# A change to a kernel

A Trainium2 kernel in raw Bass. Each change is traced through the code before it is run; then its result is given, and at the end why.

## The inputs

From the reference program:

~~~python
D_MODEL = 1024
BATCH = 1
SEQ = 512
DEPTH = 4
CHUNK = 64
N_META = 16
N_MIXERS = 3
N_POOL_LAYERS = (DEPTH + 2) // 3
N_DIFF_LAYERS = (DEPTH + 1) // 3
N_CONV_LAYERS = DEPTH // 3
POOL_WINDOWS = (2, 4, 8, 16)
POOL_GROUP = D_MODEL // len(POOL_WINDOWS)
DA_HEADS = 8
DA_HEAD_DIM = D_MODEL // (2 * DA_HEADS)
Q_BLOCK = 128
REL_BUCKETS = 32
REL_MAX_DIST = 128
CONV_WIDTH = 31
FFN_HIDDEN = ((8 * D_MODEL + 3 * 256 - 1) // (3 * 256)) * 256
RMS_EPS = 1e-6
LN_EPS = 1e-5
SUBLN_EPS = 1e-5
kernel_name = 'hybrid_pool_diffattn_conformer_trunk'
_drawn_inputs = setup_inputs
def setup_inputs(seed: int = 0) -> dict:
    key = jax.random.key(seed)
    ks = jax.random.split(key, 32)
    D, F = D_MODEL, FFN_HIDDEN
    return {
        'x': _normal(ks[0], (BATCH, SEQ, D), 1.0),
        'meta_tokens': _normal(ks[1], (N_META, D), 1.0),
        'norm_mix_g': 1.0 + _normal(ks[2], (DEPTH, D), 0.05),
        'norm_ffn_g': 1.0 + _normal(ks[3], (DEPTH, D), 0.05),
        'final_norm_g': 1.0 + _normal(ks[4], (D,), 0.05),
        'rel_bias_table': _normal(ks[5], (REL_BUCKETS, DA_HEADS), 0.5),
        'pool_w': _normal(ks[6], (N_POOL_LAYERS, len(POOL_WINDOWS), POOL_GROUP, POOL_GROUP), POOL_GROUP ** -0.5),
        'pool_b': _normal(ks[7], (N_POOL_LAYERS, D), 0.02),
        'pool_scale': 0.5 + _normal(ks[8], (N_POOL_LAYERS, D), 0.05),
        'attn_w_qkv': _normal(ks[9], (N_DIFF_LAYERS, D, 3 * D), D ** -0.5),
        'attn_w_o': _normal(ks[10], (N_DIFF_LAYERS, D, D), D ** -0.5),
        'attn_lambda_q1': _normal(ks[11], (N_DIFF_LAYERS, DA_HEAD_DIM), 0.1),
        'attn_lambda_k1': _normal(ks[12], (N_DIFF_LAYERS, DA_HEAD_DIM), 0.1),
        'attn_lambda_q2': _normal(ks[13], (N_DIFF_LAYERS, DA_HEAD_DIM), 0.1),
        'attn_lambda_k2': _normal(ks[14], (N_DIFF_LAYERS, DA_HEAD_DIM), 0.1),
        'attn_subln_g': 1.0 + _normal(ks[15], (N_DIFF_LAYERS, 2 * DA_HEAD_DIM), 0.05),
        'conv_w_in': _normal(ks[16], (N_CONV_LAYERS, D, 2 * D), D ** -0.5),
        'conv_b_in': _normal(ks[17], (N_CONV_LAYERS, 2 * D), 0.02),
        'conv_dw_w': _normal(ks[18], (N_CONV_LAYERS, CONV_WIDTH, D), CONV_WIDTH ** -0.5),
        'conv_dw_b': _normal(ks[19], (N_CONV_LAYERS, D), 0.02),
        'conv_ln_g': 1.0 + _normal(ks[20], (N_CONV_LAYERS, D), 0.05),
        'conv_ln_b': _normal(ks[21], (N_CONV_LAYERS, D), 0.02),
        'conv_w_out': _normal(ks[22], (N_CONV_LAYERS, D, D), D ** -0.5),
        'conv_b_out': _normal(ks[23], (N_CONV_LAYERS, D), 0.02),
        'ffn_w_gate': _normal(ks[24], (DEPTH, D, F), D ** -0.5),
        'ffn_w_up': _normal(ks[25], (DEPTH, D, F), D ** -0.5),
        'ffn_w_down': _normal(ks[26], (DEPTH, F, D), F ** -0.5),
    }
def setup_inputs(seed=0):
    import zlib
    import numpy as np
    out = dict(_drawn_inputs(seed))
    spreads = {}
    factors = {'conv_b_in': 6.062, 'conv_dw_b': 3.624, 'conv_ln_b': 6.416, 'conv_b_out': 4.35}
    for name, (base, spread) in spreads.items():
        noise = np.random.default_rng([zlib.crc32(name.encode()), seed]).standard_normal(out[name].shape)
        drawn = base * np.exp(spread * noise) if base else spread * noise
        out[name] = __import__('jax').numpy.asarray(drawn.astype(out[name].dtype))
    for name, factor in factors.items():
        out[name] = (out[name] * factor).astype(out[name].dtype)
    return out
~~~

## The kernel

This version passes the check below. Parts that the changes do not touch are left out, as marked.

~~~python
import math
from contextlib import ExitStack
import numpy as np
import concourse.bass as bass
from concourse import mybir
F32 = mybir.dt.float32
F32R = mybir.dt.float32r
I32 = mybir.dt.int32
ALU = mybir.AluOpType
ACT = mybir.ActivationFunctionType
ds = bass.ds
P = 128
D = 1024
SEQ = 512
META = 16
TOK = META + SEQ
HALF = TOK // 2
NB = D // P
PAIRS = NB // 2
# ... lines 20 to 25 left out
TAPS = 31
TENSOR_TAPS = 13
UPAD = TAPS - 1
WINDOWS = (2, 4, 8, 16)
EDGE = max(WINDOWS)
# ... lines 31 to 38 stand in the diff
FIRST0 = BAND0 + CUT - OVER + WIDE
LOW0 = FIRST0 + CUT
BANDS = LOW0 + EDGE
QT = SEQ // P
RMS_EPS, LN_EPS, SUBLN_EPS = 1e-6, 1e-5, 1e-5
LAM_INIT = 0.8 - 0.6 * math.exp(-0.3 * 1)
SLOT = 1024
# ... lines 46 to 52 left out
SUB = SLOT // 2
# ... lines 54 to 62 left out
(ROW_MIX, ROW_FFN, ROW_POOL_B, ROW_POOL_S, ROW_CONV_IN, ROW_DW, ROW_DWB, ROW_LNG, ROW_LNB,
 ROW_CONV_OUT, ROW_SUBLN) = 0, 4, 8, 10, 12, 14, 45, 46, 47, 48, 49
ROWS = 50
(R_POOL0, R_FFN0, R_ATTN, R_FFN1, R_CONV, R_LN, R_FFN2, R_POOL3, R_FFN3, R_FINAL) = range(10)
# ... lines 67 to 72 stand in the diff
def t5_bucket(rel):
    half, exact = BUCKETS // 2, BUCKETS // 4
# ... lines 75 to 94 left out
    for layer in range(4):
        if layer in (0, 3):
# ... lines 97 to 117 left out
class Memory:
    def __init__(self, nc, ctx):
# ... lines 120 to 122 left out
        ctx.enter_context(nc.sbuf_tensor("arena", [P, words], F32))
# ... lines 124 to 126 left out
        self.y_hi = new("y_hi", [P, NB * TOK], F32R)
# ... lines 128 to 131 left out
        self.ident = new("ident", [P, P])
        self.ones = new("ones", [P, P])
        self.vec = new("vec", [P, NB * ROWS])
# ... lines 135 to 140 stand in the diff
        self.tok_i = new("tok_i", [P, 8], I32)
        self.lam_s = new("lam_s", [P, 8])
        self.neg_lam = self.lam_s[:, 4:5]
        self.sub_gain = self.lam_s[:, 5:6]
# ... lines 145 to 147 left out
        self.z_hi = new("z_hi", [P, TILES, D], F32R)
# ... lines 149 to 151 left out
        self.x_square = new("x_square", [P, NB * TOK])
        self.lam_rows = new("lam_rows", [P, 4, HEAD_DIM])
        self.lam_prod = new("lam_prod", [P, HEAD_DIM])
        self.table = new("table", [HEADS, BUCKETS])
        self.rel = new("rel", [HEADS, REL_PITCH])
        self.vec_rows = new("vec_rows", [ROWS, D])
        self.x_rows = new("x_rows", [P, TILES, D])
# ... lines 159 to 222 left out
        self.cv_square = new("cv_square", [P, NB * TOK])
# ... lines 224 to 233 left out
        new = Placer(nc, y_at, end)
        self.out_rows = new("out_rows", [P, QT, D])
# ... lines 236 to 242 stand in the diff
        self.rel_once_out = sem("rel_once_out")
        self.rel_out = sem("rel_out")
# ... lines 245 to 248 left out
        self.vec_ready = sem("vec_ready")
# ... lines 250 to 255 stand in the diff
        self.lo_ready = sem("lo_ready")
        self.tile_used = sem("tile_used")
        self.h_ready = sem("h_ready")
        self.sumsq_ready = sem("sumsq_ready")
# ... lines 260 to 292 left out
        self.turned = sem("turned")
# ... lines 294 to 303 left out
        self.square_ready = sem("square_ready")
# ... lines 305 to 339 left out
def wait(eng, sem, value):
    if not (isinstance(value, int) and value <= 0):
        eng.wait_ge(sem, value)
# ... lines 343 to 349 stand in the diff
    if isinstance(h, int) and h == 1:
# ... lines 351 to 363 left out
def trunk(nc, a, out):
    cols, first = plan()
    tiles = len(cols)
    ctx = ExitStack()
# ... lines 368 to 373 stand in the diff
        bands_dram = nc.dram_tensor("bands_scratch", [P, 4, BANDS], F32, kind="Internal").ap()
        rel_dram = nc.dram_tensor("rel_scratch", [HEADS, P, REL_PITCH], F32, kind="Internal").ap()
        def vec_col(row, block):
            return m.vec[:, ds(block * ROWS + row, 1)]
        def blk(t, d, t0=0, n=TOK):
            return t[:, ds(d * TOK + t0, n)]
        def halves(ap, half=HALF):
            return ap if half == SEQ else ap.rearrange("p (b n) -> p b n", b=2)
# ... lines 382 to 386 left out
        def raw_of(kind, c0, c1):
            at = 2 * SLOT * (kind == "up")
# ... lines 389 to 403 left out
            return 2 * pair_of(layer, q) + (kind == "up")
# ... lines 405 to 415 stand in the diff
                              (ROW_LNB, "conv_ln_b"), (ROW_CONV_OUT, "conv_b_out")):
                n = a[name].shape[0]
# ... lines 418 to 424 stand in the diff
                sp.dma_start(m.w_raw[:, slot, at_col:at_col + width].rearrange("p (k c) -> p k c", k=src.shape[1]),
                             src).then_inc(raw_in[slot], 16)
            def free(off, i, per):
                if off >= SLOTS:
                    sp.wait_ge(s.lo_ready, off + i * per - SLOTS + 1)
# ... lines 430 to 450 left out
            def load_ffn(layer):
                wg, wu, wd = (a[name][layer] for name in ("ffn_w_gate", "ffn_w_up", "ffn_w_down"))
                part0, down0 = first[f"part{layer}"], first[f"down{layer}"]
                def load_product_pair(i, q):
                    f0 = HEAD_F + 2 * q
                    for slot, (w, f) in enumerate(((wg, f0 + 1), (wg, f0), (wu, f0 + 1), (wu, f0))):
                        if q in (0, 2 * MID_PARTS):
                            sp.wait_ge(s.lo_ready, i * 4 + (part0 + 2 * q + slot + 1))
                        else:
                            sp.wait_ge(s.op_lo, i * 12 + 3 * (2 * pair_of(layer, q) - 1 + slot // 2))
                        load(slot, 0, 4, columns(w, 0, D, i * (4 * P) + f * P), 0, SLOT)
                def load_part(i, j):
                    for c in range(4):
                        if j == 0:
                            free(part0 + c, 0, 4)
                        else:
                            sp.wait_ge(s.op_lo, i * 12 + 3 * (2 * pair_of(layer, 2 * j) - 1 + c // 2))
# ... lines 468 to 477 left out
                for d in range(NB):
                    if d < 4:
                        sp.wait_ge(s.op_lo, 3 * (2 * pair_of(layer, FFN_PAIRS) - 1 + d // 2))
# ... lines 481 to 484 left out
            for n, name in enumerate(("attn_lambda_q1", "attn_lambda_k1", "attn_lambda_q2", "attn_lambda_k2")):
                sp.dma_start(m.lam_rows[:, n, :], a[name].to_broadcast([P, HEAD_DIM])).then_inc(s.lam_in, 16)
            with nc.allow_non_contiguous_dma(reason="256 values, once"):
                sp.dma_start(m.table[:, :], a["rel_bias_table"].rearrange("b h -> h b")).then_inc(s.table_in, 16)
# ... lines 489 to 503 left out
            sp.wait_ge(s.tile_used, tiles)
            sp.dma_start(m.gain_rows[:, :], a["final_norm_g"].rearrange("(o n) -> o n", o=1).to_broadcast([P, D]))\
                .then_inc(s.gain_in, 16)
            for i in range(QT):
                sp.wait_ge(s.out_ready, i + 1)
                sp.dma_start(out[0, i * P:(i + 1) * P, :], m.out_rows[:, i, :]).then_inc(s.out_done, 16)
            sp.wait_ge(s.out_done, 16 * QT)
        @block.gpsimd
        def _(pool):
            pool.memset(m.vec_rows[:, :], 0.0).then_inc(s.vec_zeroed, 1)
# ... lines 514 to 540 left out
            diagonal = m.ident[:, :].rearrange("p (o c) -> p o c", o=1).to_broadcast([P, 4, P])
            for at in (BAND0, FIRST0):
                t = m.bands_raw[:, :, at:at + P]
                e = pool.tensor_tensor(t, t, diagonal, ALU.subtract)
            e.then_inc(s.band_built, 1)
            def sum_squares(r, hn):
                wait(pool, s.token_sums, r)
                wait(pool, s.rstd_sums, spreads(r))
                if r not in SUMS_OF_SQUARES:
# ... lines 550 to 566 stand in the diff
                last = pool.tensor_copy(m.rel[:, i0:i0 + n], m.table[:, b:b + 1].to_broadcast([HEADS, n]))
            pool.drain().then_inc(s.rel_ready, 1)
            sum_squares(R_FFN0, H_POOL0)
            sum_squares(R_ATTN, H_FFN0)
# ... lines 571 to 609 left out
            with pool.Fori(0, NB - 1) as d:
                pool.wait_ge(s.cv_ready, d + 1)
                pool.tensor_tensor(m.cv_sum[:, :], m.cv_sum[:, :], blk(m.cv, d), ALU.add).then_inc(s.cv_summed, 1)
# ... lines 613 to 621 left out
        def _(pe):
# ... lines 623 to 631 left out
            def sum_tokens(r, starts=(0, 128, 256, 384, TOK - P), bank=7):
                pe.wait_ge(s.sumsq_ready, NB * (pool_sums(r) + 1))
# ... lines 634 to 640 left out
            def sum_squares(r, square, between=None):
                nth = SUMS_OF_PAIRS.index(r)
                for j in range(PAIRS):
                    if between and j > 0:
                        between()
                    pe.wait_ge(s.square_pairs, PAIRS * nth + j + 1)
# ... lines 647 to 656 left out
            def pool_layer(name, which, r, yn, hn):
                t0 = first[name]
                def rows_times_weights(i):
# ... lines 660 to 663 left out
                    if i == 4:
                        pe.wait_ge(s.z_ready, TILES * which + 1)
                    for g in range(4):
                        if i == 0:
                            pe.wait_ge(s.lo_ready, t0 + g + 1)
                            pe.wait_ge(s.y_ready, NB * yn + 2 * g + 2)
                        out = ps[0:rows, base + g // 2, (g % 2) * 256:(g % 2 + 1) * 256]
                        for k in range(2):
                            at = (2 * g + k) * TOK + TILE_STARTS[i]
# ... lines 673 to 679 left out
                pe.wait_ge(s.h_ready, NB * hn)
# ... lines 681 to 691 left out
            def windows(d, which, hn):
                g, base = d // 2, 4 + 2 * (d % 2)
                low, high = ps[:, base, CUT:512], ps[:, base + 1, 0:WIDE]
                def z_of(i):
                    if d == 0 and i in (0, TILES - 1):
                        pe.wait_ge(s.z_ready, TILES * which + max(i + 1, TILES - 1))
                    return [t[0:TILE_ROWS[i], i, d * P:(d + 1) * P] for t in (m.z_hi, m.z_lo)]
                if d >= 2:
                    pe.wait_ge(s.h_ready, NB * hn + d - 1)
                hi, lo = z_of(0)
# ... lines 702 to 708 stand in the diff
                        mm = pe.matmul(out[:, c0:c1], z, m.bands[0:TILE_ROWS[i], g, at:at + c1 - c0],
                                       start=i == 2 and n == 0, stop=i in (1, 4) and n == 1)
                mm.then_inc(s.pooled, 1)
            def convolve(c, par):
                pe.wait_ge(s.taps_ready, c + 1)
                pe.wait_ge(s.u_lo_ready, c + 1)
                for tap in range(TENSOR_TAPS):
                    for n, (w, u) in enumerate(((m.tap_hi, m.u_hi), (m.tap_hi, m.u_lo), (m.tap_lo, m.u_hi))):
# ... lines 717 to 721 left out
            def pair_layer(name, n, e0, r, yn, hn, t0, half, conv=False, pooled=None):
                tile0 = first[name]
                def head_by_blocks():
                    if pooled is None:
                        pe.wait_ge(s.h_ready, NB * hn + 4)
# ... lines 727 to 730 left out
                    for k in range(NB):
                        pe.wait_ge(s.y_ready, NB * yn + k + 1)
# ... lines 733 to 740 left out
                def pairs(i, head, pars=range(2)):
                    for par in pars:
# ... lines 743 to 745 left out
                        elif head:
                            pe.wait_ge(s.h_ready, NB * hn + 7 + par)
                        else:
                            pe.wait_ge(s.pairs_read, i * 2 + (e0 + par - 1))
                        for c in range(2):
# ... lines 751 to 758 left out
                            for k in range(NB):
                                if head and par == 0 and c == 0:
                                    pe.wait_ge(s.y_ready, NB * yn + k + 1)
# ... lines 762 to 764 left out
                            if head and par == 0:
                                if c == 0:
                                    pe.wait_ge(s.h_ready, NB * (hn + 1))
# ... lines 768 to 781 left out
            def out_layer(name, hn, x_hi, x_lo, split, per_round, ready, ready0, entry, t0=0, half=HALF):
                tile0 = first[name]
                per = per_round * len(split)
                def round_of(i, head):
                    for g in range(per_round):
# ... lines 787 to 789 left out
                        else:
                            pe.wait_ge(s.h_ready, i * per_round + (NB * hn + g - 1))
# ... lines 792 to 825 left out
            def ffn(layer, r, yn, hn, t0=0, half=HALF, pooled=None):
# ... lines 827 to 832 left out
                def products(i, q, kind):
# ... lines 834 to 837 left out
                    def product(sub, t, bank):
                        for k in range(4):
                            at = sub * SUB + k * P
# ... lines 841 to 899 left out
                def down():
# ... lines 901 to 974 left out
            def weights_times_v(h):
                parts = [(0, META, m.wtm_hi[:, 0:QT, :].rearrange("p j e -> p (j e)"),
                          m.wtm_lo[:, 0:QT, :].rearrange("p j e -> p (j e)"), 0)]
                for i in range(QT):
                    row, cols_i = (i, slice(i * P, QT * P)) if i < QT - 1 else (1, slice(0, P))
# ... lines 980 to 1004 left out
            def attn_out(g, k):
                tile = first["attn_out"] + g
                if k == 0:
                    pe.wait_ge(s.lo_ready, tile + 1)
                    if g == 0:
                        pe.wait_ge(s.qkv_read, 3 * HEADS)
                    elif g == 1:
                        pe.wait_ge(s.scores_read, 5 * HEADS - 1)
                    elif g == 2:
                        pe.wait_ge(s.o_copied, HEADS)
                    elif g == 3:
                        pe.wait_ge(s.o_normed, HEADS)
                    elif g >= 4:
                        pe.wait_ge(s.h_ready, NB * H_ATTN + g - 3)
                pe.wait_ge(s.o_lo_ready, k + 1)
                mm = chunk(2 * (g % 4), HALF, tile % SLOTS, k * P, operand(m.o_hi, k, 0, HALF),
                           operand(m.o_lo, k, 0, HALF), k == 0, k == HEADS - 1)
                if k == HEADS - 1:
                    mm.then_inc(s.tile_used, 1)
            def turn_last_weights(h):
# ... lines 1025 to 1027 left out
                pe.transpose(ps[:, 6, P:2 * P], m.weights_meta[:, :], m.ident[:, :]).then_inc(s.turned, 1)
            def attention_step(h, par, proj, mid, old):
# ... lines 1030 to 1044 left out
                if proj and isinstance(h, int) and h == 0:
                    pe.wait_ge(s.h_ready, NB * (H_FFN0 + 1))
# ... lines 1047 to 1071 left out
                if mid:
                    banks67_free(h, "w01")
                    turn_weights(h1, (0, 1)).then_inc(s.turned, 1)
# ... lines 1075 to 1086 left out
                if mid:
                    banks67_free(h, "w2")
                    turn_weights(h1, (2,)).then_inc(s.turned, 1)
            def attention_end():
# ... lines 1091 to 1096 left out
                pe.wait_ge(s.lo_ready, first["attn_out"] + 3)
# ... lines 1098 to 1101 left out
                for k in range(2, HEADS - 1):
                    attn_out(2, k)
                banks67_free(HEADS + 1, "o")
                spread_factors(h2)
                for g in range(3):
                    attn_out(g, HEADS - 1)
                for g in range(3, NB):
# ... lines 1109 to 1128 stand in the diff
            attention_step(0, 0, True, False, False)
            attention_step(1, 1, True, True, False)
            with pe.Fori(1, HEADS // 2) as i:
# ... lines 1132 to 1135 left out
            ffn(1, R_FFN1, Y_FFN1, H_ATTN)
            pair_layer("conv_in", NB, 2 * HEAD_F, R_CONV, Y_CONV, H_FFN1, 0, HALF, conv=True)
# ... lines 1138 to 1159 left out
            pe.wait_ge(s.h_ready, NB * (H_FFN3 + 1))
            for i in range(QT):
                if i == 3:
                    pe.wait_ge(s.rstd_ready, R_FINAL + 1)
# ... lines 1164 to 1179 left out
        def _(act):
# ... lines 1181 to 1187 left out
                act.activation(m.w_hi[:, slot, 0:n], m.w_raw[:, slot, 0:n], ACT.Copy).then_inc(s.hi_ready, 1)
            def y_hi(d, hn, yn, row, t0, n):
# ... lines 1190 to 1195 stand in the diff
                    act.activation(blk(square, d), blk(src, d), ACT.Square).then_inc(s.square_ready, 1)
            def rounds(name, groups, per_group, n_rounds, epilogue, peel=False, early=0):
                tiles_of = ahead(name, groups, per_group, n_rounds)
                per_round = groups // n_rounds
                def one(i, last, ahead=0):
                    for g in range(per_round):
                        for t, n in tiles_of(last, g):
                            if not (last and g < early):
                                split_hi(t + ahead, i, per_round * per_group, n)
                        epilogue(i * per_round + g)
                if peel:
                    one(0, False, early)
                if int(peel) < n_rounds - 1:
                    with act.Fori(int(peel), n_rounds - 1) as i:
                        one(i, False)
                one(n_rounds - 1, True)
            def pool_layer(name, which, r, y_in, hn, yn, row):
# ... lines 1213 to 1215 left out
                if name == "pool0":
                    act.wait_ge(s.vec_ready, 1)
                    for d in range(NB):
                        y_hi(d, H_IN, Y_POOL0, ROW_MIX + 0, 0, TOK)
                    act.wait_ge(s.band_built, 1)
                    act.activation(m.bands[:, :, 0:LOW0], m.bands_raw[:, :, :], ACT.Copy).then_inc(s.band_hi_ready, 1)
# ... lines 1222 to 1228 stand in the diff
                if name == "pool0":
                    act.wait_ge(s.band_ready, 1)
                    act.dma_start(bands_dram, m.bands[:, :, :].bitcast(F32)).then_inc(s.bands_out, 16)
                act.wait_ge(s.tok_ready, which + 1)
                for i in range(TILES):
                    if i < TILES - 1:
                        act.wait_ge(s.z_done, (TILES - 1) * which + i + 1)
                    else:
                        act.wait_ge(s.tile_used, tile0 + 4)
# ... lines 1238 to 1243 stand in the diff
                    y_hi(d, hn, yn, row, 0, TOK)
                    act.activation(blk(m.x_square, d), blk(m.h, d), ACT.Square).then_inc(s.square_ready, 1)
                if name == "pool0":
                    act.wait_ge(s.rel_ready, 1)
                    act.dma_start(rel_once, m.rel[:, :]).then_inc(s.rel_once_out, 16)
            def ffn(layer, hn, yn, row, t0=0, n=TOK):
                f0, hw = HEAD_F * layer, n // 2
                part0, down0 = first[f"part{layer}"], first[f"down{layer}"]
                def factor_hi(dst, src):
                    act.activation(dst, src, ACT.Copy).then_inc(s.t_hi_ready, 1)
                def pair(f):
# ... lines 1255 to 1261 left out
                    act.activation(blk(m.hid_hi, f, t0, n), m.hid[:, 0:n], ACT.Copy).then_inc(s.hid_hi_ready, 1)
# ... lines 1263 to 1333 left out
                def down_tiles():
                    act.wait_ge(s.products, PRODUCTS * (2 * pair_of(layer, FFN_PAIRS) - 1))
                    for c in range(2):
# ... lines 1337 to 1344 stand in the diff
                act.wait_ge(s.scores_read, h * 5 + (j + 1))
                for c in range(2):
                    e = act.activation(m.scores[0:rows, c, 0:keys], m.scores[0:rows, c, 0:keys], ACT.Exp,
                                       bias=m.neg_max[0:rows, c:c + 1], accum_out=m.row_sum[0:rows, 5 * c + j:5 * c + j + 1])
                e.then_inc(s.exps_ready, 1)
            def weights_hi(h, what, j0, j1):
                act.wait_ge(s.turned, turn_number(h, what) + 1)
# ... lines 1352 to 1360 left out
            def copy_rows(h):
                act.wait_ge(s.pv_done, h + 1)
                wait(act, s.o_lo_ready, h)
                wait(act, s.o_guessed, h)
# ... lines 1365 to 1367 left out
                act.activation(m.o_sq[:, :], m.o_raw[:, :], ACT.Square).then_inc(s.o_squares, 1)
            def o_hi(h):
                act.wait_ge(s.o_normed, h + 1)
                act.activation(blk(m.o_hi, h), m.o_raw[:, :], ACT.Copy).then_inc(s.o_hi_ready, 1)
            def attention_step(h, proj, mid, old):
# ... lines 1373 to 1386 left out
                if mid:
                    act.wait_ge(s.turned, turn_number(h, "v") + 1)
# ... lines 1389 to 1406 left out
                if proj:
                    wait(act, s.scores_done, h * 5)
                    for c, (hi, x) in enumerate(((m.q_hi, m.q), (m.k_hi, m.k))):
# ... lines 1410 to 1413 left out
                    exponentials(h1, 4)
# ... lines 1415 to 1422 stand in the diff
            for t in range(2):
                split_hi(t, 0, 0, cols[t])
            pool_layer("pool0", 0, R_POOL0, Y_POOL0, H_POOL0, Y_FFN0, ROW_FFN + 0)
            act.wait_ge(s.lam_sums, 1)
            act.activation(m.lam_s[:, 2:4], m.lam_s[:, 0:2], ACT.Exp).then_inc(s.lam_exps, 1)
# ... lines 1428 to 1431 left out
            ffn(0, H_FFN0, Y_ATTN, ROW_MIX + 1)
# ... lines 1433 to 1435 left out
            with act.Fori(3, HEADS) as h:
# ... lines 1437 to 1443 stand in the diff
                conv_parity[0] += 1
                wait(act, s.conv_done, c - 1)
                for tap in range(TENSOR_TAPS):
                    for dst, w in ((m.tap_hi, m.vec_hi), (m.tap_lo, m.vec_lo)):
                        e = act.activation(dst[:, par, tap, :], m.ident[:, :], ACT.Copy,
                                           scale=w[:, ds(c * ROWS + (ROW_DW + tap), 1)].bitcast(F32))
                e.then_inc(s.taps_ready, 1)
                act.wait_ge(s.pairs_read, c + (2 * HEAD_F + 1))
                act.activation(m.cv_sig[:, :], m.cv_gate[:, :], ACT.Sigmoid, bias=vec_col(ROW_CONV_IN + 1, c))\
# ... lines 1453 to 1463 left out
            for c in range(NB):
                act.wait_ge(s.cv_scaled, c + 1)
                act.activation(blk(m.cv, c), blk(m.cv, c), ACT.Silu, scale=vec_col(ROW_LNG, c),
                               bias=vec_col(ROW_LNB, c)).then_inc(s.cv_silu_ready, 1)
                act.wait_ge(s.cv_silu_ready, c + 1)
                act.activation(blk(m.cv_hi, c), blk(m.cv, c), ACT.Copy).then_inc(s.cv_hi_ready, 1)
            def conv_out(d):
                y_hi(d, H_CONV, Y_FFN2, ROW_FFN + 2, 0, TOK)
                act.activation(blk(m.cv_square, d), blk(m.h, d), ACT.Square).then_inc(s.square_ready, 1)
# ... lines 1473 to 1479 stand in the diff
                if n == 0:
# ... lines 1481 to 1485 left out
            def y_lo(d, yn, row, t0, n):
                dve.wait_ge(s.y_hi_ready, d + (NB * yn + 1))
# ... lines 1488 to 1504 left out
            def add_squares(r, j, square):
                dve.wait_ge(s.square_ready, squares_before(r) + 2 * j + 2)
                a, b = blk(square, 2 * j), blk(square, 2 * j + 1)
                dve.tensor_tensor(a, a, b, ALU.add).then_inc(s.square_pairs, 1)
            def rstd_of(r, eps, n=5, spread=True):
# ... lines 1510 to 1529 left out
                dve.tensor_copy(halves(m.rstd[:, :]), banks(6, HALF)).then_inc(s.rstd_ready, 1)
                dve.drain()
            def rounds(name, groups, per_group, n_rounds, epilogue, before=None, early=0, first_part=None):
                tiles_of = ahead(name, groups, per_group, n_rounds)
                per_round = groups // n_rounds
                def one(i, last, head=False):
                    for g in range(per_round):
                        if first_part and early:
                            first_part(i * per_round + g)
                        for t, n in tiles_of(last, g):
                            if not (last and g < early):
                                split_lo(t + (early if head else 0), i, per_round * per_group, n)
                        if first_part and not early:
                            first_part(i * per_round + g)
                        if head and g == 0 and before:
                            before()
                        epilogue(i * per_round + g)
                begin = 0
                if before or early:
                    one(0, False, True)
                    begin = 1
                if begin < n_rounds - 1:
                    with dve.Fori(begin, n_rounds - 1) as i:
                        one(i, False)
                one(n_rounds - 1, True)
            def pool_layer(name, which, r, yn, hn, row):
                tile0 = first[name]
                def add_windows(d):
# ... lines 1558 to 1561 left out
                    dve.scalar_tensor_tensor(out=blk(m.h, d), in0=means, scalar=vec_col(ROW_POOL_S + which, d),
                                             in1=blk(m.h, d), op0=ALU.mult, op1=ALU.add).then_inc(s.h_ready, 1)
                for c in (2, 3):
                    split_lo(tile0 + c, 0, 0, cols[tile0 + c])
                if name == "pool0":
                    for d in range(NB):
                        y_lo(d, Y_POOL0, ROW_MIX + 0, 0, TOK)
                    dve.wait_ge(s.band_hi_ready, 1)
                    dve.tensor_tensor(m.bands[:, :, LOW0:BANDS], m.bands_raw[:, :, FIRST0:FIRST0 + EDGE],
# ... lines 1571 to 1576 stand in the diff
                    two = [t[0:n, i, :].rearrange("p (b n) -> p b n", b=2) for t in (m.z_lo, m.z_hi)]
                    dve.scalar_tensor_tensor(out=two[0], in0=ps[0:n, base:base + 2, :], scalar=m.tok_r[0:n, i:i + 1],
# ... lines 1579 to 1587 left out
            def out_rounds(name, per_group, n_rounds, half, t0, bank_bias, yn, row, sets=(0, 4), early=0):
                def add(d):
# ... lines 1590 to 1599 left out
                    e.then_inc(s.h_ready, 1)
                def low(d):
# ... lines 1602 to 1605 left out
            def ffn(layer, r, yn, row, t0=0, half=HALF):
# ... lines 1607 to 1617 left out
                def factor_lo(nth, first_t, n_t, src):
                    dve.wait_ge(s.t_hi_ready, 4 * layer + nth)
                    at = (slice(None), slice(first_t, first_t + n_t) if n_t > 1 else first_t, slice(None), slice(0, hw))
                    dve.tensor_tensor(m.t_lo[at], src, m.t_hi[at].bitcast(F32), ALU.subtract).then_inc(s.t_ready, 1)
                def factors_first():
                    low, high = x_blocks(True, hw), x_blocks(False, hw)
# ... lines 1624 to 1627 left out
                def factors_second():
                    low, high = x_blocks(True, hw), x_blocks(False, hw)
# ... lines 1630 to 1633 left out
                    dve.tensor_tensor(low[:, 0], high[:, 1], low[:, 0], ALU.subtract).then_inc(s.x_made, 1)
# ... lines 1635 to 1657 left out
                def operands_lo(i, q, kind, step):
                    mat = matrix_of(layer, q, kind)
                    c0, c1, sub = ((1, 4, 0), (2, 4, 3), (0, 2, 5))[step - 1]
                    hi, lo = ring[kind]
                    at = slice(sub * SUB, (sub + c1 - c0) * SUB)
# ... lines 1663 to 1677 left out
                def add_c11(i, q, kind):
                    dst, at = (m.gate4, 0) if kind == "gate" else (m.up4, HALF)
# ... lines 1680 to 1811 left out
            def weights_lo(h, what, j0, j1):
# ... lines 1813 to 1815 left out
                at = (slice(None), slice(0, keys), slice(j0 * P, (j1 + 1) * P))
# ... lines 1817 to 1824 left out
            def guess_factors(h, step):
                dve.wait_ge(s.turned, turn_number(step, "sums") + 1)
                dve.scalar_tensor_tensor(out=m.o_x[:, :], in0=ps[:, 6, 0:QT + 1], scalar=1.0 / P,
                                         in1=m.row_eps[:, :], op0=ALU.mult, op1=ALU.add).then_inc(s.turned_lo, 1)
# ... lines 1829 to 1833 left out
            def norm_rows(h, step):
                dve.wait_ge(s.turned, turn_number(step, "o") + 1)
# ... lines 1836 to 1850 left out
            def attention_step(h, par, proj, mid, old):
# ... lines 1852 to 1908 left out
                    split_lo(t0 + 5, h, 4, SLOT)
# ... lines 1910 to 1935 stand in the diff
                                     in1=m.lam_s[:, 2:3], op0=ALU.add, op1=ALU.subtract)
            ffn(0, R_FFN0, Y_ATTN, ROW_MIX + 1)
# ... lines 1938 to 1941 left out
            with dve.Fori(2, HEADS // 2) as i:
# ... lines 1943 to 1956 left out
            def conv_block(c):
# ... lines 1958 to 1967 left out
                dve.scalar_tensor_tensor(out=m.cv_u[:, UPAD:], in0=m.cv_a[:, :], scalar=vec_col(ROW_CONV_IN, c),
                                         in1=m.cv_sig[:, :], op0=ALU.add, op1=ALU.mult).then_inc(s.u_ready, 1)
# ... lines 1970 to 2012 left out
            for c in range(NB):
                dve.tensor_tensor(blk(m.cv, c), blk(m.cv, c), m.rstd[:, :], ALU.mult).then_inc(s.cv_scaled, 1)
# ... lines 2015 to 2046 left out
~~~

## The check

Each version is built for the chip and then run in the instruction-level simulator with its race detector on. The run must end, and the outputs must be finite and agree with the reference within bounds. A version can fail by a data race, a semaphore race, a deadlock, NaN or inf, wrong values, a read of memory that it has not written, or a refusal by the build. The simulator fills memory that was never written with NaN and refuses most reads of bytes that still belong to an earlier tile.

## Change 1, to the kernel above

~~~diff
--- before.py
+++ after.py
@@ -31,8 +31,9 @@
 CUT = 2 * P
 OVER = CUT - EDGE + 1
 TILES = 5
-TILE_STARTS = (0, P, OVER, OVER + P, OVER + 2 * P)
-TILE_ROWS = (P, P, P, P, TOK - OVER - 2 * P)
+LAST = 32
+TILE_STARTS = (0, P, OVER, OVER + P, TOK - LAST)
+TILE_ROWS = (P, P, P, TOK - LAST - OVER - P, LAST)
 WIDE = TOK - CUT
 BAND0 = TILE_STARTS[-1] - CUT
 BAND_N = P + EDGE
@@ -67,6 +68,7 @@
 SUMS_OF_ROWS = (R_POOL0,)
 SUMS_OF_PAIRS = (R_LN,)
 SUMS_OF_SQUARES = (R_FFN0, R_FFN2, R_FFN3)
+SUMS_OF_TWO = (R_ATTN, R_FFN1, R_CONV, R_POOL3, R_FINAL)
 (H_IN, H_POOL0, H_FFN0, H_ATTN, H_FFN1, H_CONV, H_FFN2, H_POOL3, H_FFN3) = range(9)
 (Y_POOL0, Y_FFN0, Y_ATTN, Y_FFN1, Y_CONV, Y_FFN2, Y_POOL3, Y_FFN3) = range(8)
 SPREADS = (R_FFN0, R_ATTN, R_FFN1, R_CONV, R_LN, R_FFN2, R_FFN3)
@@ -135,6 +137,7 @@
         self.rstd = new("rstd", [P, TOK])
         self.sumsq = new("sumsq", [P, TOK])
         self.square = new("square", [P, TOK])
+        self.two_squares = (self.square[:, :], self.rstd[:, :])
         self.tok_x = new("tok_x", [P, 8])
         self.tok_r = new("tok_r", [P, 8])
         self.tok_t = new("tok_t", [P, 8])
@@ -236,7 +239,6 @@
         self.gain_rows = new("gain_rows", [P, D])
 class Semaphores:
     def __init__(self, sem):
-        self.x_in = sem("x_in")
         self.vec_in = sem("vec_in")
         self.lam_in = sem("lam_in")
         self.table_in = sem("table_in")
@@ -250,6 +252,7 @@
         self.consts_ready = sem("consts_ready")
         self.rel_ready = sem("rel_ready")
         self.rows_turned = sem("rows_turned")
+        self.turned_read = sem("turned_read")
         self.lam_sums = sem("lam_sums")
         self.lam_exps = sem("lam_exps")
         self.hi_ready = sem("hi_ready")
@@ -343,7 +346,7 @@
 def pool_sums(r):
     return sum(x not in SUMS_OF_PAIRS + SUMS_OF_ROWS for x in range(r))
 def squares_before(r):
-    return NB * sum(x in SUMS_OF_PAIRS + SUMS_OF_SQUARES for x in range(r))
+    return NB * sum(x not in SUMS_OF_ROWS for x in range(r))
 def spreads(r):
     return sum(x < r for x in SPREADS)
 def turn_number(h, what):
@@ -368,6 +371,7 @@
     with ctx:
         m = Memory(nc, ctx)
         s = Semaphores(lambda name: ctx.enter_context(nc.semaphore(name)))
+        x_in = [ctx.enter_context(nc.semaphore(f"x_in{i}")) for i in range(TILES)]
         raw_in = [ctx.enter_context(nc.semaphore(f"raw_in{i}")) for i in range(SLOTS)]
         ps = ctx.enter_context(nc.psum_tensor("ps", [P, 8, 512], F32))
         rel_once = nc.dram_tensor("rel_once", [HEADS, REL_PITCH], F32, kind="Internal").ap()
@@ -405,11 +409,11 @@
         block = ctx.enter_context(nc.Block())
         @block.sync
         def _(sp):
-            sp.dma_start(m.x_rows[0:META, 0, :], a["meta_tokens"]).then_inc(s.x_in, 16)
-            sp.dma_start(m.x_rows[META:P, 0, :], a["x"][0, 0:P - META, :]).then_inc(s.x_in, 16)
+            sp.dma_start(m.x_rows[0:META, 0, :], a["meta_tokens"]).then_inc(x_in[0], 16)
+            sp.dma_start(m.x_rows[META:P, 0, :], a["x"][0, 0:P - META, :]).then_inc(x_in[0], 16)
             for i in range(1, TILES):
-                t, n = TILE_STARTS[i] - META, TILE_ROWS[i]
-                sp.dma_start(m.x_rows[0:n, i, :], a["x"][0, t:t + n, :]).then_inc(s.x_in, 16)
+                t, n = TILE_STARTS[i] - META, LAST if i == TILES - 1 else P
+                sp.dma_start(m.x_rows[0:n, i, :], a["x"][0, t:t + n, :]).then_inc(x_in[i], 16)
             sp.wait_ge(s.vec_zeroed, 1)
             for row, name in ((ROW_MIX, "norm_mix_g"), (ROW_FFN, "norm_ffn_g"), (ROW_POOL_B, "pool_b"),
                               (ROW_POOL_S, "pool_scale"), (ROW_DWB, "conv_dw_b"), (ROW_LNG, "conv_ln_g"),
@@ -418,7 +422,8 @@
                 sp.dma_start(m.vec_rows[row:row + n, :], a[name]).then_inc(s.vec_in, 16)
             sp.dma_start(m.vec_rows[ROW_CONV_IN:ROW_CONV_IN + 2, :],
                          a["conv_b_in"].rearrange("o (r n) -> (o r) n", r=2)).then_inc(s.vec_in, 16)
-            sp.dma_start(m.vec_rows[ROW_DW:ROW_DW + TAPS, :], a["conv_dw_w"][0]).then_inc(s.vec_in, 16)
+            for t, n in ((0, 16), (16, TAPS - 16)):
+                sp.dma_start(m.vec_rows[ROW_DW + t:ROW_DW + t + n, :], a["conv_dw_w"][0, t:t + n, :]).then_inc(s.vec_in, 16)
             sp.dma_start(m.vec_rows[ROW_SUBLN:ROW_SUBLN + 1, 0:P], a["attn_subln_g"]).then_inc(s.vec_in, 16)
             def load(off, i, per, src, at_col, width):
                 slot = off % SLOTS
@@ -550,17 +555,15 @@
                     pool.wait_ge(s.h_ready, NB * hn + 1)
                 pool.memset(m.sumsq[:, :], 0.0)
                 pool.drain()
-                with pool.Fori(0, NB) as d:
-                    if r in SUMS_OF_SQUARES:
-                        pool.wait_ge(s.square_ready, d + (squares_before(r) + 1))
-                        square = blk(m.cv_square if r == R_FFN2 else m.x_square, d)
-                    else:
-                        pool.wait_ge(s.h_ready, d + (NB * hn + 1))
-                        pool.tensor_tensor(m.square[:, :], blk(m.h, d), blk(m.h, d), ALU.mult)
+                with pool.Fori(0, PAIRS) as i:
+                    for par in range(2):
+                        pool.wait_ge(s.square_ready, i * 2 + (squares_before(r) + par + 1))
+                        if r in SUMS_OF_TWO:
+                            square = m.two_squares[par]
+                        else:
+                            square = blk(m.cv_square if r == R_FFN2 else m.x_square, i * 2 + par)
+                        pool.tensor_tensor(m.sumsq[:, :], m.sumsq[:, :], square, ALU.add).then_inc(s.sumsq_ready, 1)
                         pool.drain()
-                        square = m.square[:, :]
-                    pool.tensor_tensor(m.sumsq[:, :], m.sumsq[:, :], square, ALU.add).then_inc(s.sumsq_ready, 1)
-                    pool.drain()
             pool.wait_ge(s.table_in, 16)
             pool.memset(m.rel[:, REL_N:], 0.0)
             for i0, n, b in bucket_runs():
@@ -702,7 +705,7 @@
                 pe.matmul(low, hi, m.bands[:, g, FIRST0:FIRST0 + CUT], start=True, stop=False)
                 pe.matmul(low, lo, m.bands[:, g, FIRST0:FIRST0 + CUT], start=False, stop=False)
                 pe.matmul(low[:, 0:EDGE], hi, m.bands[:, g, LOW0:BANDS], start=False, stop=False)
-                for i, out, c0, c1 in ((1, low, 0, CUT), (2, high, 0, WIDE), (3, high, 0, WIDE), (4, high, 0, WIDE)):
+                for i, out, c0, c1 in ((1, low, P, CUT), (2, high, 0, WIDE), (3, high, OVER + P - CUT - 1, CUT), (4, high, WIDE - LAST, WIDE)):
                     hi, lo = z_of(i)
                     at = BAND0 + c0 + (CUT if i > 1 else 0) - TILE_STARTS[i]
                     for n, z in enumerate((hi, lo)):
@@ -1109,20 +1112,23 @@
                     for k in range(HEADS):
                         attn_out(g, k)
             pe.wait_ge(s.consts_ready, 1)
-            pe.wait_ge(s.x_in, 16 * (TILES + 1))
-            for d in range(NB):
-                wait(pe, s.h_ready, d - 2)
-                for i, t in enumerate(TILE_STARTS):
-                    n = OVER - P if i == 1 else TILE_ROWS[i]
-                    at = 512 - OVER + t if t < OVER else t - OVER
-                    mm = pe.transpose(ps[:, 2 * (d % 3) + (t >= OVER), at:at + n], m.x_rows[0:n, i, d * P:(d + 1) * P],
-                                      m.ident[0:n, 0:n])
+            for _ in range(10):
+                pe.matmul(ps[:, 6, 0:P], m.ones[:, :], m.ones[:, :], start=True, stop=True)
+            for i, n in enumerate(TILE_ROWS):
+                pe.wait_ge(x_in[i], 32 if i == 0 else 16)
+                if i >= 3:
+                    pe.wait_ge(s.turned_read, i - 2)
+                for d in range(NB):
+                    mm = pe.transpose(ps[:, 2 * (i % 3) + d // 4, (d % 4) * P:(d % 4) * P + n],
+                                      m.x_rows[0:n, i, d * P:(d + 1) * P], m.ident[0:n, 0:n])
                 mm.then_inc(s.rows_turned, 1)
-            pe.wait_ge(s.vec_in, 16 * 11)
+            pe.wait_ge(s.vec_in, 16 * 12)
             for d in range(NB):
                 mm = pe.transpose(ps[:, 7, d * ROWS:(d + 1) * ROWS], m.vec_rows[:, d * P:(d + 1) * P],
                                   m.ident[0:ROWS, 0:ROWS])
             mm.then_inc(s.rows_turned, 1)
+            for _ in range(14):
+                pe.matmul(ps[:, 6, 0:P], m.ones[:, :], m.ones[:, :], start=True, stop=True)
             pe.wait_ge(s.vec_ready, 1)
             pool_layer("pool0", 0, R_POOL0, Y_POOL0, H_POOL0)
             ffn(0, R_FFN0, Y_FFN0, H_POOL0, pooled=0)
@@ -1190,6 +1196,10 @@
                 act.wait_ge(s.h_ready, d + (NB * hn + 1))
                 act.activation(blk(m.y_hi, d, t0, n), blk(m.h, d, t0, n), ACT.Copy, scale=vec_col(row, d))\
                    .then_inc(s.y_hi_ready, 1)
+            def square_of(r, hn, d, par):
+                act.wait_ge(s.h_ready, d + (NB * hn + 1))
+                act.wait_ge(s.sumsq_ready, d + (NB * pool_sums(r) - 1))
+                act.activation(m.two_squares[par], blk(m.h, d), ACT.Square).then_inc(s.square_ready, 1)
             def squares(ready, ready0, src, square):
                 for d in range(NB):
                     act.wait_ge(ready, ready0 + d + 1)
@@ -1222,7 +1232,7 @@
                 else:
                     act.wait_ge(s.token_sums, r + 1)
                 act.wait_ge(s.vec_bias_ready, 1)
-                for d in range(NB):
+                def add_bias(d):
                     act.wait_ge(s.y_ready, NB * y_in + d + 1)
                     act.activation(blk(m.h, d), blk(m.h, d), ACT.Identity, bias=m.pool_bs[:, which, d:d + 1])\
                        .then_inc(s.h_biased, 1)
@@ -1238,6 +1248,9 @@
                     base, n = 2 * (i % 4), TILE_ROWS[i]
                     act.activation(m.z_hi[0:n, i, :].rearrange("p (b n) -> p b n", b=2), ps[0:n, base:base + 2, :],
                                    ACT.Copy, scale=m.tok_r[0:n, i:i + 1]).then_inc(s.z_hi_ready, 1)
+                    if i < TILES - 1:
+                        add_bias(2 * i)
+                        add_bias(2 * i + 1)
                 for c in (4, 5):
                     split_hi(tile0 + c, 0, 0, cols[tile0 + c])
                 for d in range(NB):
@@ -1337,8 +1350,13 @@
                         split_hi(down0 + c, 0, 0, LAST_F * P)
                 product_pair(0, FFN_PAIRS - 1, 2 * LAST_PAIRS - 2, down_tiles, nothing, nothing)
                 mixed_hi(0, FFN_PAIRS - 1, 2 * LAST_PAIRS - 2)
-                rounds(f"down{layer}", NB, 1, 2,
-                       lambda d: None if row is None else y_hi(d, hn, yn, row, 0, TOK))
+                blocks = [0]
+                def high(d):
+                    if row is not None:
+                        y_hi(d, hn, yn, row, 0, TOK)
+                    square_of((R_ATTN, R_CONV, R_POOL3, R_FINAL)[layer], hn, d, blocks[0] % 2)
+                    blocks[0] += 1
+                rounds(f"down{layer}", NB, 1, 2, high)
             def exponentials(h, j):
                 rows = P if j < QT else META
                 keys = META + (j + 1) * P if j < QT else META
@@ -1415,8 +1433,8 @@
                 if old and not mid:
                     o_hi(h2)
             act.wait_ge(s.tok_cleared, 1)
-            act.wait_ge(s.x_in, 16 * (TILES + 1))
             for i, n in enumerate(TILE_ROWS):
+                act.wait_ge(x_in[i], 32 if i == 0 else 16)
                 e = act.activation(m.row_squares[0:n, i, :], m.x_rows[0:n, i, :], ACT.Square,
                                    accum_out=m.tok_x[0:n, i:i + 1])
             e.then_inc(s.token_sums, 1)
@@ -1437,7 +1455,12 @@
                 attention_step(h, True, True, True)
             attention_step(HEADS, False, True, True)
             attention_step(HEADS + 1, False, False, True)
-            rounds("attn_out", NB, 1, 2, lambda d: y_hi(d, H_ATTN, Y_FFN1, ROW_FFN + 1, 0, TOK), True, 2)
+            blocks = [0]
+            def attn_out(d):
+                y_hi(d, H_ATTN, Y_FFN1, ROW_FFN + 1, 0, TOK)
+                square_of(R_FFN1, H_ATTN, d, blocks[0] % 2)
+                blocks[0] += 1
+            rounds("attn_out", NB, 1, 2, attn_out, True, 2)
             ffn(1, H_FFN1, Y_CONV, ROW_MIX + 2)
             def conv_gate(c):
                 par = conv_parity[0] % 2
@@ -1473,7 +1496,7 @@
             rounds("conv_out", NB, 1, 2, conv_out, True, 2)
             ffn(2, H_FFN2, Y_POOL3, ROW_MIX + 3)
             pool_layer("pool3", 1, R_POOL3, Y_POOL3, H_POOL3, Y_FFN3, ROW_FFN + 3)
-            ffn(3, None, None, None, META, SEQ)
+            ffn(3, H_FFN3, None, None, META, SEQ)
         @block.vector
         def _(dve):
             def split_lo(t, i, per, n):
@@ -1571,6 +1594,15 @@
                                       m.bands[:, :, FIRST0:FIRST0 + EDGE].bitcast(F32), ALU.subtract)\
                        .then_inc(s.band_ready, 1)
                 rstd_of(r, RMS_EPS, TILES, False)
+                if name == "pool0":
+                    dve.wait_ge(s.lam_in, 16 * 4)
+                    for n in range(2):
+                        dve.drain()
+                        e = dve.tensor_tensor_reduce(out=m.lam_prod[:, :], in0=m.lam_rows[:, 2 * n, :],
+                                                     in1=m.lam_rows[:, 2 * n + 1, :], scale=1.0, scalar=0.0, op0=ALU.mult,
+                                                     op1=ALU.add, accum_out=m.lam_s[:, n:n + 1])
+                    e.then_inc(s.lam_sums, 1)
+                    dve.tensor_scalar(m.sub_gain[:, :], vec_col(ROW_SUBLN, 0), 1.0 - LAM_INIT, None, ALU.mult)
                 for i in range(TILES):
                     base, n = 2 * (i % 4), TILE_ROWS[i]
                     dve.wait_ge(s.z_hi_ready, TILES * which + i + 1)
@@ -1910,26 +1942,23 @@
                 if old and not mid:
                     norm_rows(h2, h)
                     o_lo(h2)
-            for d in range(NB):
-                dve.wait_ge(s.rows_turned, d + 1)
-                turned = ps[:, 2 * (d % 3):2 * (d % 3) + 2, :].rearrange("p b n -> p (b n)")[:, 512 - OVER:512 - OVER + TOK]
-                dve.tensor_copy(blk(m.h, d), turned).then_inc(s.h_ready, 1)
+            for i, n in enumerate(TILE_ROWS):
+                dve.wait_ge(s.rows_turned, i + 1)
+                at = TILE_STARTS[i]
+                for b in range(2):
+                    e = dve.tensor_copy(m.h[:, 4 * b * TOK:4 * (b + 1) * TOK].rearrange("p (d t) -> p d t", d=4)[:, :, at:at + n],
+                                        ps[:, 2 * (i % 3) + b, :].rearrange("p (d t) -> p d t", d=4)[:, :, 0:n])
+                if i < TILES - 1:
+                    e.then_inc(s.turned_read, 1)
+            e.then_inc(s.h_ready, NB)
             for t in range(2):
                 split_lo(t, 0, 0, cols[t])
-            dve.wait_ge(s.rows_turned, NB + 1)
+            dve.wait_ge(s.rows_turned, TILES + 1)
             dve.tensor_copy(m.vec[:, :], ps[:, 7, 0:NB * ROWS]).then_inc(s.vec_ready, 1)
             dve.drain()
             by_block = m.vec[:, :].rearrange("p (d r) -> p r d", d=NB)
             dve.tensor_tensor(m.pool_bs[:, :, :], by_block[:, ROW_POOL_B:ROW_POOL_B + 2, :],
                               by_block[:, ROW_POOL_S:ROW_POOL_S + 2, :], ALU.mult).then_inc(s.vec_bias_ready, 1)
-            dve.wait_ge(s.lam_in, 16 * 4)
-            for n in range(2):
-                dve.drain()
-                e = dve.tensor_tensor_reduce(out=m.lam_prod[:, :], in0=m.lam_rows[:, 2 * n, :],
-                                             in1=m.lam_rows[:, 2 * n + 1, :], scale=1.0, scalar=0.0, op0=ALU.mult,
-                                             op1=ALU.add, accum_out=m.lam_s[:, n:n + 1])
-            e.then_inc(s.lam_sums, 1)
-            dve.tensor_scalar(m.sub_gain[:, :], vec_col(ROW_SUBLN, 0), 1.0 - LAM_INIT, None, ALU.mult)
             pool_layer("pool0", 0, R_POOL0, Y_FFN0, H_POOL0, ROW_FFN + 0)
             dve.wait_ge(s.lam_exps, 1)
             dve.scalar_tensor_tensor(out=m.neg_lam[:, :], in0=m.lam_s[:, 3:4], scalar=-LAM_INIT,
~~~

### Trace

1. Hunks in order:
 - Tiling constants: `LAST = 32`, new `TILE_STARTS`, `TILE_ROWS`; `BAND0`, `FIRST0`, `LOW0`, `BANDS` shift.
 - `SUMS_OF_TWO`; `two_squares` aliasing `m.square` and `m.rstd`.
 - `s.x_in` becomes `x_in[0..4]`; `s.turned_read` is new; `squares_before` counts every r but `R_POOL0`.
 - SP: input DMAs per semaphore; `conv_dw_w` in two DMAs.
 - Pool: sums of squares read ACT's squares.
 - PE: windows limited in columns; input transposes by tile, banks 0-5; dummy matmuls into bank 6; `vec_in` 16*12.
 - ACT: `square_of`, `add_bias` interleaved, new epilogues for down and attn_out, per-tile `x_in` waits, `H_FFN3`.
 - DVE: lambda block moved into `pool_layer`; copies of `m.h` by tile.

2. Constants. OVER=241, TOK=528, so starts are (0,128,241,369,496) and rows (128,128,128,127,32). Tile 3 ends at 496, where tile 4 begins; tile 4 ends at 528. BAND0=240, WIDE=272, FIRST0=240+256-241+272=527, LOW0=783, BANDS=799. All but WIDE shrink by one, so there is no space growth here.

3. Windows. A tile row s feeds outputs j=s..s+15 after the tile start, at column BAND0+j.
 - i=1: c 128..256, at=240+128-128=240; tokens 128..255, j=0..127. Skipped columns 0..127 precede the tile.
 - i=2: c 0..272, at=255, end 527=FIRST0; it starts the group over all 272 columns.
 - i=3: c0=241+128-256-1=112, at=240+112+256-369=239, end 383. Token 368 is j=-1, a zero column. The last row, 126, reaches token 495+15=510, below 512.
 - i=4: c 240..272, at=240; tokens 496..527.
 Does a cut column lose a term? None of the new bounds above drops a nonzero j. `start` stays at i=2, n=0, and the first low matmul covers 256 columns, so later narrower writes accumulate on set bits. The code building `bands_raw` is left out; the printed uses are symbolic in BAND0 and FIRST0.

4. Input DMAs. Tiles 1..3 load 128 rows: tile 3 reads x[353:481]; tile 4 reads x[480:512], 32 rows. Tile 0 gets 16+112 rows on `x_in[0]`, and both waiters ask for 32, the full sum. No row is out of range. The vec DMAs number 8 in the loop, one conv_b_in, two conv_dw_w and one subln: 12, matching `16 * 12`; 16+15 rows = TAPS.

5. Transposes. Tile i writes banks 2*(i%3) and the next: 0/1, 2/3, 4/5, 0/1, 2/3. At i=3 PE waits `turned_read` 1, at i=4 it waits 2. DVE increments after the second of tile i's two copies, so tile 0's banks 0 and 1 have been read before tile 3 is written. Each bank holds four 128-column pieces; DVE reads only `0:n` of each, so column 127 for tile 3 is not read unwritten.

6. Copies into `m.h`: a view [128,4,528] sliced at:at+n. Tiles cover 0..128, 128..256, 241..369, 369..496, 496..528; the overlap 241..255 is rewritten by the same engine with the same values. `h_ready` then rises by NB=8 on the last copy. Do readers waiting for d+1 see a partial block? The count goes 0 to 8 after the last tile, so none does. An engine increment of 8 is not the skill's usual 1 for compute; the printed lines contain no rule that refuses it, and the passing code already gives increments as an argument. This remains a slight build risk.

7. Dummy matmuls: fp32 `m.ones` by `m.ones`, 128 columns, bank 6. At the start nobody else is in bank 6; after the vec transposes DVE reads banks 0-5 and 7. The Trainium skill's PSUM page makes a collision a matter of bank and quadrant, so these are apart. PE next writes bank 6 at pool tile i=3 with base 6, in queue order. Whether `consts_ready` covers `m.ones` lies in left-out Pool lines; the name and the placing of both constants suggest it.

8. Bank reuse into pool0: PE waits `vec_ready` (bank 7 read) and `y_ready`, which follows `h_ready` 8, so banks 0-5 are read.

9. Sum counters. `square_ready` gets 8 for each of FFN0, ATTN, FFN1, CONV, LN, FFN2, POOL3, FFN3, FINAL, in ACT program order. `squares_before` gives 0, 8, 16, 24, 32, 40, 48, 56, 64. Pool at R_ATTN waits 9 first and 16 last. `add_squares` for LN waits 32+2j+2. The counts agree.

10. Double buffer: block d waits `sumsq_ready >= 8*pool_sums(r)+d-1`, hence blocks 0..d-2 consumed. For d=0 it needs all but the previous round's block 7, which is in another buffer; d=1 needs all of it. The `blocks[0]` parity over traced groups runs 0,1,0,1 per four, and a round has four groups, so it agrees with d%2; Pool's `par` likewise.

11. Is `m.rstd` still live when square block 1 lands there? For ATTN the layer's rstd scales the hidden values, all of which enter each down output; `h_ready` for block 1 follows those matmuls. FFN1 follows attention, CONV, POOL3 and FINAL follow a down stage. DVE rewrites rstd only after PE's sums, which wait all eight `sumsq_ready`. The scaling lines are left out, but the dataflow orders them.

12. Deadlock? ACT in down waits Pool for d-1 sums; in `sum_squares` Pool waits only `token_sums`, `rstd_sums`, `h_ready` and ACT's earlier squares. Block d's weights are split before epilogue d, so PE and DVE can reach `h_ready`. Layer 3 now waits on H_FFN3, which DVE signals; the squares read all 528 columns of finite `m.h`.

13. `add_bias(2i)`, `(2i+1)` for i=0..3 gives d=0..7 in order. Each waits `y_ready`, after both y readers of `m.h`; for pool3 `token_sums` is waited as well. ACT's z tile 4 follows without a cycle: DVE's `z_lo` needs only `z_hi_ready`.

14. Lambda block: `lam_sums` is produced inside DVE's `pool_layer`, before its `add_windows`; ACT waits for it only after its own `pool_layer`. `lam_in` has no new dependence, and `dve.drain()` precedes each reduce. `neg_lam` comes after `lam_exps`. ACT's row squares of 127 rows leave tok_x row 127 as cleared.

15. Weighing: no certain fault appears. The riskiest new access is ACT's square into `m.rstd`; `act.wait_ge(s.h_ready, d + (NB * hn + 1))` and the `sumsq_ready` wait close it. Residual doubt lies in the increment by 8 and in left-out band and constant lines. The forecast is a pass.

Verdict before the run: it passes the check (chance of passing: 80 in 100).

### Result

The version failed with a data race.

~~~text
RaceCondition: Single-core race (core 0)
WRITE(h_49) without proper synchronization with prior op WRITE(h_49) which is DVE instruction #3, but this WRITE is only synchronized with DVE instructions through #0.
Prior Instruction I-15174 : DVE TensorCopy wait:S[rows_turned]>=2 out=[dt.float32@h_49_set+128:[[4224, 128], [528, 4], [1, 128]]] in=[dt.float32@ps_set+1024:[[4096, 128], [1, 512]]] 
Current Instruction I-15177 : DVE TensorCopy wait:S[rows_turned]>=3 out=[dt.float32@h_49_set+241:[[4224, 128], [528, 4], [1, 128]]] in=[dt.float32@ps_set+2048:[[4096, 128], [1, 512]]] 
~~~

## Why change 1 failed

Another version passed the same check. Against the failing version:

~~~diff
--- before.py
+++ after.py
@@ -1944,10 +1944,11 @@
                     o_lo(h2)
             for i, n in enumerate(TILE_ROWS):
                 dve.wait_ge(s.rows_turned, i + 1)
-                at = TILE_STARTS[i]
+                seen = CUT - OVER if i == 2 else 0
+                at = TILE_STARTS[i] + seen
                 for b in range(2):
-                    e = dve.tensor_copy(m.h[:, 4 * b * TOK:4 * (b + 1) * TOK].rearrange("p (d t) -> p d t", d=4)[:, :, at:at + n],
-                                        ps[:, 2 * (i % 3) + b, :].rearrange("p (d t) -> p d t", d=4)[:, :, 0:n])
+                    e = dve.tensor_copy(m.h[:, 4 * b * TOK:4 * (b + 1) * TOK].rearrange("p (d t) -> p d t", d=4)[:, :, at:at + n - seen],
+                                        ps[:, 2 * (i % 3) + b, :].rearrange("p (d t) -> p d t", d=4)[:, :, seen:n])
                 if i < TILES - 1:
                     e.then_inc(s.turned_read, 1)
             e.then_inc(s.h_ready, NB)
~~~

The fault is a write over a write in `m.h`. The tiles start at 0, 128, 241, 369 and 496. Tile 1's copy covers tokens 128 to 255 and tile 2's covers 241 to 368, so both write tokens 241 to 255 of every block.

The new loop copies `[:, :, at:at + n]` whole. Its only wait is `dve.wait_ge(s.rows_turned, i + 1)`, which PE raises. PE first waits for `turned_read` at i = 3, so `rows_turned` reaching 3 says nothing about DVE's copy of tile 1.

The message names this pair: I-15174 writes at offset 128, I-15177 at 241, both 128 tokens wide in four blocks. The b = 1 copies overlap likewise. The deciding rule comes from the message: two DVE writes to the same bytes need synchronization even on one engine.

In the kernel before the change, `n = OVER - P if i == 1` cut tile 1 to 113 rows in PE, and one copy per block wrote `m.h`.

The repair sets `seen` to 15 for i = 2. It writes from token 256, `n - seen` = 113 wide, and reads PSUM from `seen`. The regions become disjoint, which removes the cause. On a chip (not run), both transposes carry the same input rows, x[225:240], so either order leaves equal values. Only the checker objects.

The trace in hindsight. Step 6 went wrong. It found the exact overlap, "241..255 is rewritten by the same engine with the same values", and closed on that. It assumed that one engine's queue orders two writes for the checker, and that equal values excuse a race. Neither was tested.

The printed code pointed the other way. The loop has no drain and no wait on a DVE semaphore between tiles 1 and 2, while DVE code elsewhere puts `dve.drain()` between the two reduces. The removed `n = OVER - P if i == 1` had cut exactly this overlap.

Step 6's build risk over an increment of 8 did not materialise: the build accepted it, and the passing version keeps `e.then_inc(s.h_ready, NB)`. Step 3 called the column for j = -1 zero, though the lines that build the band are left out. Step 15 ranked the `m.rstd` square as the riskiest access; the passing version keeps it.

To carry over. When a copy is regrouped by tiles that overlap, intersect the destination ranges of successive copies. Under this race detector two DVE writes to the same bytes need a DVE completion between them, even when the values are equal.
